# A change to a kernel

A Trainium2 kernel in raw Bass. Each change is traced through the code before it is run; then its result is given, and at the end why.

## The inputs

From the reference program:

~~~python
D_MODEL = 1024
BATCH = 1
SEQ = 512
DEPTH = 1
DEC_BATCH = 8
DEC_SEQ = 1
PAST_LEN = 4096
PAGE_SIZE = 128
N_META = 16
MLA_HEADS = 8
Q_LORA = 384
KV_LORA = 256
NOPE_DIM = 64
ROPE_DIM = 32
V_DIM = 64
ROPE_THETA = 10000.0
Q_BLOCK = 128
RET_HEADS = 4
RET_DK = 128
RET_DV = 128
RET_CHUNK = 128
D_FF = 2816
CONV_W = 3
LN_EPS = 1e-5
RMS_EPS = 1e-6
ALPHA = (2 * DEPTH) ** 0.25
BETA = (8 * DEPTH) ** -0.25
IN_SIZES = (Q_LORA, KV_LORA, ROPE_DIM, RET_HEADS * RET_DK, RET_HEADS * RET_DK, RET_HEADS * RET_DV, RET_HEADS * RET_DV, D_MODEL, D_MODEL)
N_IN = Q_LORA + KV_LORA + ROPE_DIM + 2 * RET_HEADS * RET_DK + 2 * RET_HEADS * RET_DV + 2 * D_MODEL
kernel_name = 'mla_retention_convffn_hybrid_step'
~~~

The reference program's inputs, by name, type and shape:

~~~text
x_prompt: float32 [1, 512, 1024]
x_sample: float32 [8, 1, 1024]
cache_kv_latent: float32 [1, 320, 128, 256]
cache_k_rope: float32 [1, 320, 128, 32]
state_retention: float32 [1, 8, 4, 128, 128]
state_ffn_conv: float32 [1, 8, 2, 2816]
page_table: int32 [8, 32]
meta_tokens: float32 [16, 1024]
ln0_g: float32 [1024]
ln0_b: float32 [1024]
w_in: float32 [1, 1024, 4768]
q_norm_g: float32 [1, 384]
kv_norm_g: float32 [1, 256]
w_uq: float32 [1, 384, 8, 96]
w_uk: float32 [1, 256, 8, 64]
w_uv: float32 [1, 256, 8, 64]
ret_gn_g: float32 [1, 512]
w_attn_out: float32 [1, 512, 1024]
w_ret_out: float32 [1, 512, 1024]
w_o: float32 [1, 1024, 1024]
ln1_g: float32 [1, 1024]
ln1_b: float32 [1, 1024]
w_ffn_in: float32 [1, 1024, 5632]
conv_w: float32 [1, 3, 2816]
conv_b: float32 [1, 2816]
w_ffn_out: float32 [1, 2816, 1024]
ln2_g: float32 [1, 1024]
ln2_b: float32 [1, 1024]
~~~

## The kernel

This version passes the check below. Parts that the changes do not touch are left out, as marked.

~~~python
from contextlib import ExitStack, contextmanager
import numpy as np
import concourse.bass as bass
from concourse import mybir
ALU = mybir.AluOpType
ACT = mybir.ActivationFunctionType
F32 = mybir.dt.float32
F32R = mybir.dt.float32r
I32 = mybir.dt.int32
AX = mybir.AxisListType.X
P = 128
D = 1024
KT = D // P
SEQ, META, DEC = 512, 16, 8
# ... lines 15 to 18 left out
HEADS, NOPE, ROPE, VD = 8, 64, 32, 64
QD_ = NOPE + ROPE
QL, KVL = 384, 256
RH, RD = 4, 128
# ... lines 23 to 26 left out
NCH = 8
# ... lines 28 to 34 left out
SLOT_W = 256
# ... lines 36 to 38 left out
def shape_constants():
# ... lines 40 to 46 left out
    rc, rs = rope_rows(RD // 2)
    mc, ms = rope_rows(ROPE // 2)
    c = {"ret_rope": np.stack([rc, rs], 1), "mla_rope": np.concatenate([mc, ms], 0)}
# ... lines 50 to 76 left out
    for g in range(4):
        for j in range(2 * HEADS):
            m[32 * g + j, 26 + HEADS * g + j % HEADS] = 1.0
    c["small"] = m
    return c
class Count:
    def __init__(self, sem, step=1, start=0):
        self.sem, self.step, self.n, self.term, self.inside = sem, step, start, 0, False
    def add(self, k=1):
        assert not k or not Count.looping or self.inside, f"not declared in the loop: {self.sem}"
        self.n += k
    def after(self, k=1):
        self.add(k)
        assert self.n > 0, f"a wait against zero: {self.sem}"
        return self.term + self.n * self.step
    looping = False
@contextmanager
def loop(eng, count, per):
    with eng.Fori(0, count) as i:
        begun = {}
        for c, k in per.items():
            begun[c], c.term, c.inside = c.n, i * (k * c.step), True
        Count.looping = True
        yield i
        Count.looping = False
        bad = {str(c.sem): (c.n - begun[c], k) for c, k in per.items() if c.n - begun[c] != k}
        assert not bad, f"counts per iteration differ (found, declared): {bad}"
    for c, k in per.items():
        c.n += (count - 1) * k
        c.term, c.inside = 0, False
def build(nc, ins, outs):
    ctx = ExitStack()
    with ctx:
# ... lines 110 to 124 left out
        WH = fixed("w_hi", [P, 2, 8, SLOT_W], F32R)
        WL = fixed("w_lo", [P, 2, 8, SLOT_W], F32R)
# ... lines 127 to 131 left out
        SMALL = fixed("small_consts", [P, 58])
# ... lines 133 to 137 left out
        QS = fixed("q_sample", [P, HEADS, DEC])
# ... lines 139 to 145 left out
        IDX = fixed("page_rows", [P, DEC, NCH + 1], I32)
        IDB = fixed("page_rows_now", [P, 2, NCH + 1], I32)
        CN8 = fixed("latent_new_T", [P, 2, DEC])
# ... lines 149 to 172 left out
        (CTOK, QN, CNT, MR, KRT, KRO, UQ, UK, TQ, QT, KTB, VB, UKT, SG), e2 = plan(
            32768, ("c_tok", [P, NT, KVL]), ("q_lat", [P, 3, COLS]), ("c_lat", [P, 2, COLS]),
            ("mla_rope", [P, COLS]), ("k_rope_T", [P, COLS]), ("k_rope_tok", [P, NT, ROPE]),
            ("w_uq", [P, 3, 2, P]), ("w_uk", [P, 2, P]), ("rope_tmp", [P, 2, COLS]), ("q_heads", [P, 2, COLS]),
            ("k_heads", [P, 2, COLS]), ("v_pair", [P, NT, P]), ("w_uk_T", [P, 2, 2, P]),
            ("gate_out", [P, 2, 2, COLS]))
        (QSQ, RIN), _ = plan(e2, ("lat_sq", [P, 3, COLS]), ("lat_rms", [P, COLS]))
        (EX, SD, PTS), e3 = plan(e2, ("probs", [P, 2, 528]), ("diag", [P, 2, P]), ("probs_T", [P, 2, NT, P]))
        (PGC,), _ = plan(0, ("pages_c", [P, 2, NPAGES, KVL]))
        (CTX, QAB, UV), _ = plan(e3, ("c_tok0", [T0, KVL]), ("q_abs", [P, 2, DEC, HEADS]), ("w_uv", [P, 2, 512]))
        assert PGC.shape[2] * KVL * 4 == 32768
        (PGR, RTT, SCB, PB, PHL, QRB, SSM, OL, SPART, OPART, QB), e4 = plan(
            65536, ("pages_r", [P, 2, NPAGES, ROPE]), ("rope_T", [P, NCH, P]),
            ("scores", [P, 2, 33, HEADS]), ("p_sample", [P, 2, 33, HEADS]), ("p_parts", [P, 32, 2 * HEADS], F32R),
            ("q_rope_blocks", [P, DEC, 4, HEADS]), ("sm", [P, 2, 40]), ("o_lat", [P, 2, HEADS, DEC]),
            ("score_parts", [P, 2, 512]), ("out_parts", [2 * HEADS, KVL]), ("q_parts", [P, 2, 224], F32R))
# ... lines 189 to 194 stand in the diff
            ("attn_lo", [P, 4, COLS], F32R), ("ret_hi", [P, 4, COLS], F32R), ("ret_lo", [P, 4, COLS], F32R),
            ("gates", [P, 2, 2, COLS]))
        YK = at("y_tok", 84000, [P, NT, D])
        assert e5 <= 84000
        XF1 = at("x1_feat", 0, [P, KT, COLS])
        GB1 = at("ln1_gb", 68608, [P, 2, D])
        NH = FFN_TILES[0]
        (FH, FL, AB, ACC, GL, HF), e6 = plan(
            0, ("ffn_hi", [P, NH, COLS], F32R), ("ffn_lo", [P, NH, COLS], F32R), ("a_rows", [P, 2, 2 + META + SEQ]),
            ("conv_acc", [P, 2, COLS]), ("gelu", [P, 2, COLS]), ("h_f32", [P, 2, COLS]))
        (GB2, CST), e7 = plan(e6, ("ln2_gb", [P, 2, D]), ("conv_out", [P, 3, P]))
        assert e7 <= 84000, e7
        assert KT * COLS * 4 == 2 * 4 * COLS * 4
        PS = ctx.enter_context(nc.psum_tensor("PS", [P, 8, 512], F32))
        def pair(p, lo=0, hi=P):
# ... lines 210 to 221 left out
        names = ("consts_landed consts2_landed vectors_T_ready stats_ready std_ready x_normed ln_turned x_hi_ready "
# ... lines 223 to 227 left out
                 "rope_pages0 rope_pages1 rope_turned rope_back chunk_turned ct_act ct_dve chunk_scored q_parts parts_back page_hi page_split p_hi p_split o_parts lat_turned s_full s_bank_free mx_ready mx_turned "
                 "dg_ready mx_spread shifted exp_s sum_ready sum_spread rs_ready pv_chunk pv_full olat_ready a_s_full "
# ... lines 230 to 234 left out
        s_pg = [[sem(f"pages_landed{j}_{c}") for c in range(NCH)] for j in range(2)]
        S = sems
# ... lines 237 to 256 left out
        def evac_cols(t):
            c0, r = tile_cols(t)
            return slice(c0, c0 + r), r
# ... lines 260 to 263 left out
        def _(sp):
# ... lines 265 to 268 left out
            def slot(par, parts, first=False):
                if not first:
                    sp.wait_ge(raw_free.sem, raw_free.after())
                for dst, src in parts:
                    sp.dma_start(dst, src).then_inc(s_win[par], 16)
            def cols_slot(n, w, c0, c1, nk=8, k0=0, first=False):
                par = n % 2
                slot(par, [(RAW[:, par, 0:nk, 0:P], w[:, k0:k0 + nk, bass.ds(c0, P)]),
# ... lines 277 to 298 left out
            sp.dma_start(SMALL[:], consts["small"].ap()).then_inc(c2, 16)
# ... lines 300 to 356 left out
            store(outs[2][0, 0, 0:META, :], CTX[DEC:T0, :])
            store(outs[2][0, 0, META:, :].rearrange("(t p) c -> p t c", p=P), CTOK[:, 1:NT, :])
            store(outs[6][0, :, 0, :], CTX[0:DEC, :])
# ... lines 360 to 428 left out
        def _(pool):
# ... lines 430 to 451 left out
            def chunk(par, c):
                nc.gpsimd.indirect_dma_start(
                    out=PGC[:, par, 4 * c:4 * c + 4, :].rearrange("p r c -> p (r c)"), out_offset=None,
                    in_=lat_rows, in_offset=bass.IndirectOffsetOnAxis(ap=IDB[:, par, c:c + 1], axis=0)
                ).then_inc(s_pg[par][c], 16)
            def rope_page(par):
                nc.gpsimd.indirect_dma_start(
                    out=PGR[:, par, :, :].rearrange("p r c -> p (r c)"), out_offset=None, in_=rope_rows,
                    in_offset=bass.IndirectOffsetOnAxis(ap=IDB[:, par, NCH:NCH + 1], axis=0)
# ... lines 461 to 464 left out
            for c in range(NCH):
# ... lines 466 to 473 left out
            for c in range(NCH):
                chunk(1, c)
            s_full, page_split = Count(S["s_full"]), Count(S["page_split"])
            with loop(pool, 3, {chain: 2, s_full: 2, page_split: 2 * NCH}) as i:
                for par in range(2):
                    pool.wait_ge(s_full.sem, s_full.after())
# ... lines 480 to 482 left out
                    for c in range(NCH):
                        pool.wait_ge(page_split.sem, page_split.after())
# ... lines 485 to 503 left out
        def _(act):
# ... lines 505 to 509 left out
            def hi(n, nk=8, first=False):
# ... lines 511 to 514 left out
                nc.scalar.activation(WH[:, par, 0:nk], RAW[:, par, 0:nk], ACT.Copy).then_inc(s_whi, 1)
            def to_features(dst, g0, b0, early_hi=None):
                for t in range(NT):
# ... lines 518 to 526 left out
                    nc.scalar.activation(XH[:, :, cols], dst[:, :, cols], ACT.Copy).then_inc(S["x_hi_ready"], 1)
# ... lines 528 to 537 left out
            def swap(scale):
                for lo in (0, 64):
                    ins_ = nc.scalar.activation(two(SW[lo:lo + 64, :]), pair(0, 64 - lo, 128 - lo), ACT.Copy,
                                                scale=scale)
                ins_.then_inc(S["swap_ready"], 1)
            def centred():
                act.wait_ge(fa[2].sem, fa[2].after())
                nc.scalar.activation(two(OC[:]), pair(2), ACT.Copy)
# ... lines 546 to 549 left out
            def ret_head(prev, n_next):
                if prev:
                    hi(1)
                act.wait_ge(fa[0].sem, fa[0].after())
                if prev:
# ... lines 555 to 557 left out
                nc.scalar.activation(two(RV[:]), pair(1), ACT.Copy).then_inc(s_free[1], 1)
                if prev:
# ... lines 560 to 563 left out
                if prev:
# ... lines 565 to 567 left out
                if prev:
# ... lines 569 to 584 left out
            nc.scalar.activation(two(QN[:, 0, :]), pair(0), ACT.Copy).then_inc(s_free[0], 1)
            act.wait_ge(done.sem, done.after())
            nc.scalar.activation(two(QN[:, 1, :]), pair(1), ACT.Copy).then_inc(s_free[1], 1)
            act.wait_ge(fa[0].sem, fa[0].after())
            nc.scalar.activation(two(QN[:, 2, :]), pair(0), ACT.Copy).then_inc(chain.sem, 1)
# ... lines 590 to 598 left out
            nc.scalar.activation(two(CNT[:, 0, :]), pair(0), ACT.Copy).then_inc(s_free[0], 1)
            act.wait_ge(done.sem, done.after())
            nc.scalar.activation(two(CNT[:, 1, :]), pair(1), ACT.Copy).then_inc(chain.sem, 1)
# ... lines 602 to 605 left out
            nc.scalar.activation(two(QSQ[:, 2, :]), pair(3), ACT.Sqrt, bias=EPS[:, 1:2], scale=1.0 / KVL
# ... lines 607 to 642 left out
            def probs_back(t):
                act.wait_ge(probs_turned.sem, probs_turned.after())
                r = tile_cols(t)[1]
                if t:
                    k = min(t, 3)
                    nc.scalar.activation(PTS[:, 0, 1:k + 1, :], PS[:, 4, P:(k + 1) * P].rearrange(
                        "p (k c) -> p k c", k=k), ACT.Copy)
                nc.scalar.activation(PTS[0:META, 0, 0, 0:r], PS[0:META, 4, 0:r], ACT.Copy).then_inc(S["pt_act"], 1)
# ... lines 651 to 663 left out
            with loop(act, 4, {landed[0]: 2, landed[1]: 2, reuse: 2, done: 2, gate_full: 6, stored[0]: 1,
                               stored[1]: 1, nmax: NT, probs_turned: NT, turn_free: 4}) as p:
                gate_pair(p)
            for j in range(2):
                act.wait_ge(stored[j].sem, stored[j].after(1))
            hi(N_MERGE + 1, 4)
            ct, scored, shifted = Count(S["chunk_turned"]), Count(S["chunk_scored"]), Count(S["shifted"])
            rope_t, exp_s, pv = Count(S["rope_turned"]), Count(S["exp_s"]), Count(S["pv_chunk"])
            def chunk_hi(c):
                act.wait_ge(ct.sem, ct.after())
                if c >= 2:
                    act.wait_ge(scored.sem, scored.after())
                j = c % 2
                nc.scalar.activation(CTH[:, j].rearrange("p a b -> p (a b)"),
                                     PS[:, 2 * j:2 * j + 2, :].rearrange("p a b -> p (a b)"), ACT.Copy
                                     ).then_inc(S["ct_act"], 1)
# ... lines 680 to 722 stand in the diff
            nc.scalar.activation(BH[:], BT[:], ACT.Copy).then_inc(S["ab_hi"], 1)
            m_added = Count(S["m_added"])
            def merge(jj, nk_next0, nk_next1):
                act.wait_ge(done.sem, done.after())
                hi(N_MERGE + 2, nk_next0)
                act.wait_ge(done.sem, done.after())
                hi(N_MERGE + 3, nk_next1)
                act.wait_ge(m_added.sem, m_added.after())
                nc.scalar.activation(MH[:, bass.ds(jj * 2, 2), :], GG[:, 0], ACT.Copy, scale=0.5
                                     ).then_inc(S["m_hi"], 1)
            with loop(act, 3, {landed[0]: 2, landed[1]: 2, reuse: 2, done: 2, m_added: 1}) as jj:
                merge(jj, 4, 4)
            merge(3, 8, 8)
            def out_pair(jj, more):
                act.wait_ge(fa[0].sem, fa[0].after())
                nc.scalar.activation(two(TT[:, bass.ds(jj * 4, 1), :].rearrange("p a c -> p (a c)")), pair(0),
                                     ACT.Copy).then_inc(s_free[0], 1)
                act.wait_ge(done.sem, done.after())
                nc.scalar.activation(two(TT[:, bass.ds(jj * 4 + 1, 1), :].rearrange("p a c -> p (a c)")), pair(1),
                                     ACT.Copy).then_inc(s_free[1], 1)
                hi(N_O)
                act.wait_ge(fa[2].sem, fa[2].after())
                nc.scalar.activation(two(TT[:, bass.ds(jj * 4 + 2, 1), :].rearrange("p a c -> p (a c)")), pair(2),
                                     ACT.Copy).then_inc(s_free[2], 1)
                act.wait_ge(done.sem, done.after())
                nc.scalar.activation(two(TT[:, bass.ds(jj * 4 + 3, 1), :].rearrange("p a c -> p (a c)")), pair(3),
                                     ACT.Copy).then_inc(s_free[3], 1)
# ... lines 750 to 757 left out
            def conv_start(m, f):
# ... lines 759 to 762 left out
                nc.scalar.activation(AB[:, m, 2:2 + HALF - DEC], PS[:, 2 * m, DEC:HALF], ACT.Copy)
                nc.scalar.activation(AB[:, m, 2 + HALF - DEC:], PS[:, 2 * m + 1, 0:HALF], ACT.Copy).then_inc(chain.sem, 1)
                chain.add()
                nc.scalar.activation(CSP[:, bass.ds(f, 1), :].rearrange("p a c -> p (a c)"),
                                     PS[:, 2 * m + 1, HALF - 2:HALF], ACT.Copy)
                nc.scalar.activation(css(f), PS[:, 2 * m, 0:DEC].rearrange("p (k r) -> p k r", k=2),
                                     ACT.Copy).then_inc(s_free[m], 1)
# ... lines 770 to 775 left out
            for part, nf in enumerate(FFN_TILES):
                f0 = sum(FFN_TILES[:part])
                def ffn_in_pair(i, next_a, next_b):
# ... lines 779 to 784 left out
                    for m in range(2):
                        act.wait_ge(h_ready.sem, h_ready.after())
                        nc.scalar.activation(FH[:, bass.ds(i * 2 + m, 1), :].rearrange("p a c -> p (a c)"), HF[:, m],
                                             ACT.Copy).then_inc(S["h_hi"], 1)
# ... lines 789 to 798 left out
                def out_cols(jj, hi_a, hi_b):
                    act.wait_ge(done.sem, done.after())
                    hi_a()
                    if not last:
                        act.wait_ge(fa[0].sem, fa[0].after())
                        nc.scalar.activation(two(TT[:, bass.ds(jj * 2, 1), :].rearrange("p a c -> p (a c)")), pair(0),
                                             ACT.Copy).then_inc(s_free[0], 1)
                    act.wait_ge(done.sem, done.after())
                    if not last:
                        nc.scalar.activation(two(TT[:, bass.ds(jj * 2 + 1, 1), :].rearrange("p a c -> p (a c)")),
                                             pair(1), ACT.Copy).then_inc(s_free[1], 1)
                    hi_b()
                per = {landed[0]: 2, landed[1]: 2, reuse: 2, done: 2}
                if not last:
                    per[fa[0]] = 1
                with loop(act, 3, per) as jj:
# ... lines 815 to 822 left out
        def _(dve):
# ... lines 824 to 828 left out
            def lo(n, nk=8):
                par = n % 2
                dve.wait_ge(whi.sem, whi.after())
                V.tensor_tensor(WL[:, par, 0:nk], RAW[:, par, 0:nk], WH[:, par, 0:nk].bitcast(F32), ALU.subtract
                                ).then_inc(s_wsplit, 1)
            def norm_tiles(x):
                for t in range(NT):
                    r = tile_cols(t)[1]
                    if x is XK:
# ... lines 838 to 886 left out
            def head_const(h, c0, n):
                return HC[:, bass.ds(h, 1), c0:c0 + n].rearrange("p a c -> p (a c)")
            C_KD, C_KD0, C_G1, C_GP = (2 * P + T0 + j for j in range(4))
            def outputs_back(h):
                dve.wait_ge(fd[3].sem, fd[3].after())
                V.tensor_copy(OT[:, DEC:T0], PS[:, 7, DEC:T0])
                V.tensor_copy(OT[:, T0:], PS[:, 6, :])
                dve.wait_ge(fd[2].sem, fd[2].after())
                dve.wait_ge(state_landed.sem, state_landed.after())
                V.scalar_tensor_tensor(ST[:].rearrange("p (a b) v -> p a (b v)", a=2),
                                       ST[:].rearrange("p (a b) v -> p a (b v)", a=2), head_const(h, C_G1, 1),
                                       PS[:, 4:6, :], ALU.mult, ALU.add).then_inc(S["sn_ready"], 1)
# ... lines 899 to 911 left out
            def ret_head(h, prev):
                if prev:
                    lo(1)
                rotate(RK[:], RD ** -0.5, S["k_feat"])
                if prev:
                    outputs_back(h - 1)
# ... lines 918 to 934 left out
                if prev:
# ... lines 936 to 939 left out
                if prev:
# ... lines 941 to 957 left out
            outputs_back(RH - 1)
            sample_back()
            for c in range(NCH):
                V.tensor_scalar(IDX[:, :, c], PTI[:], 32.0, SMALL[:, 25:26], ALU.mult, ALU.add)
            V.tensor_scalar(IDX[:, :, NCH], PTI[:], 4.0, SMALL[:, 24:25], ALU.mult, ALU.add).then_inc(chain.sem, 1)
            dve.wait_ge(chain.sem, chain.after())
            for c in range(1, NCH):
# ... lines 965 to 1003 left out
            V.tensor_copy(CN8[:], CNT[:, :, 0:DEC]).then_inc(S["lat_normed"], 1)
# ... lines 1005 to 1008 left out
            V.tensor_copy(CTX[:], PS[0:T0, 6, 0:KVL])
# ... lines 1010 to 1014 left out
            def softmax(t):
# ... lines 1016 to 1028 left out
                else:
                    V.tensor_tensor(SD[0:r, :, 0:META], diag[:, :, 0:META],
                                    SMALL[0:r, 0:META].unsqueeze(1).to_broadcast([r, 2, META]), ALU.add).then_inc(chain.sem, 1)
# ... lines 1032 to 1057 left out
            def attn_pair(p):
# ... lines 1059 to 1076 left out
                for ct in range(2):
                    last = V.tensor_copy(QAB[:, ct, :, bass.ds(p * 2, 2)].rearrange("p b h -> p h b"),
                                         PS[:, 6, 16 * ct:16 * ct + 16].rearrange("p (h b) -> p h b", h=2))
# ... lines 1080 to 1106 left out
            ct_a, s_full, page_hi = Count(S["ct_act"]), Count(S["s_full"]), Count(S["page_hi"])
            bank_free, mxt, mxs = Count(S["s_bank_free"]), Count(S["mx_turned"]), Count(S["mx_spread"])
            exp_s, sums, pv_full = Count(S["exp_s"]), Count(S["sum_spread"]), Count(S["pv_full"])
            p_hi, lat_turned = Count(S["p_hi"]), Count(S["lat_turned"])
            def split_query(b):
                q = QAB[:, :, bass.ds(b, 1), :].rearrange("p a b h -> p a (b h)")
                V.tensor_copy(QB[:, :, 96:96 + HEADS], q).then_inc(chain.sem, 1)
                dve.wait_ge(chain.sem, chain.after())
                V.tensor_tensor(QB[:, :, 96 + HEADS:96 + 2 * HEADS], q, QB[:, :, 96:96 + HEADS].bitcast(F32), ALU.subtract
                                ).then_inc(S["q_parts"], 1)
            def chunk_lo(c):
                dve.wait_ge(ct_a.sem, ct_a.after())
                j = c % 2
                V.tensor_tensor(CTL[:, j].rearrange("p a b -> p (a b)"),
                                PS[:, 2 * j:2 * j + 2, :].rearrange("p a b -> p (a b)"),
                                CTH[:, j].rearrange("p a b -> p (a b)").bitcast(F32), ALU.subtract
# ... lines 1123 to 1129 stand in the diff
                V.tensor_tensor(PHL[:, :, HEADS:2 * HEADS], PB[:, par, 0:NPAGES], PHL[:, :, 0:HEADS].bitcast(F32),
                                ALU.subtract).then_inc(S["p_split"], 1)
            def scores_back(par, b):
                dve.wait_ge(s_full.sem, s_full.after())
                V.tensor_copy(SCB[:, par, 0:32, :].rearrange("p k h -> p (k h)"), PS[:, 6, 0:256])
                V.tensor_scalar(SCB[0:DEC, par, 32, :], PS[0:DEC, 6, 256:264], SMALL[0:DEC, bass.ds(b + 16, 1)], None,
                                ALU.add).then_inc(S["s_bank_free"], 1)
                dve.wait_ge(bank_free.sem, bank_free.after())
                V.reduce_max(SSM[:, par, 0:8], SCB[:, par].rearrange("p k h -> p h k"), AX).then_inc(S["mx_ready"], 1)
            def max_rows(par):
                dve.wait_ge(mxt.sem, mxt.after())
                V.reduce_max(SSM[0:8, par, 8:9], PS[0:8, 7, 0:P], AX).then_inc(chain.sem, 1)
                dve.wait_ge(chain.sem, chain.after())
                V.tensor_scalar(SSM[0:8, par, 16:24], IDENT[0:8, 0:8], SSM[0:8, par, 8:9], None, ALU.mult
                                ).then_inc(S["dg_ready"], 1)
            def shift(par):
                dve.wait_ge(mxs.sem, mxs.after())
                V.tensor_tensor(SCB[:, par], SCB[:, par],
                                PS[:, 7, P:P + 8].unsqueeze(1).to_broadcast([P, 33, 8]), ALU.subtract
                                ).then_inc(S["shifted"], 1)
            def sum_rows(par):
                dve.wait_ge(exp_s.sem, exp_s.after())
                V.reduce_sum(SSM[:, par, 24:32], PB[:, par].rearrange("p k h -> p h k"), AX).then_inc(S["sum_ready"], 1)
            def inv_sum(par):
                dve.wait_ge(sums.sem, sums.after())
                V.reciprocal(SSM[:, par, 32:40], PS[:, 7, P + 8:P + 16]).then_inc(S["rs_ready"], 1)
                V.memset(SCB[:, par, 32, :], NEG).then_inc(chain.sem, 1)
                dve.wait_ge(chain.sem, chain.after())
# ... lines 1158 to 1199 stand in the diff
            for hh in range(2):
                last = V.tensor_copy(AT[64 * hh:64 * hh + 64, :, 0:DEC],
                                     PS[64 * hh:64 * hh + 64, 7, 0:64].rearrange("p (a c) -> p a c", a=4)
                                     [:, :, 8 * hh:8 * hh + 8])
            last.then_inc(S["a_done"], 1)
            ab = Count(S["ab_hi"])
            for hi_, lo_, full in ((AH, AL, AT), (BH, BL, BT)):
                dve.wait_ge(ab.sem, ab.after())
                V.tensor_tensor(lo_[:], full[:], hi_[:].bitcast(F32), ALU.subtract).then_inc(S["ab_split"], 1)
            gates, m_hi, m_added = Count(S["gates_back"], 16), Count(S["m_hi"]), Count(S["m_added"])
            done.n = N_MERGE
            def merge(jj, nk):
                dve.wait_ge(gates.sem, gates.after(2))
                dve.wait_ge(fd[0].sem, fd[0].after())
                V.scalar_tensor_tensor(two(GG[:, 0, 0]), two(GG[:, 0, 0]), 1.0, pair(0), ALU.add, ALU.mult
# ... lines 1215 to 1269 left out
            for part, nf in enumerate(FFN_TILES):
# ... lines 1271 to 1309 left out
                per = {whi: 2}
                if last_part:
                    per[fd[0]], per[done] = 1, 2
                with loop(dve, 3, per) as jj:
# ... lines 1314 to 1336 left out
        def _(pe):
# ... lines 1338 to 1340 left out
            def tile(par, m, nk, xh, xl, k0, p, done=None, start=True, stop=True, halves=(0, 1), banks=None):
                for k in range(nk):
                    for w, xs in ((WH, (xh, xl)), (WL, (xh,))):
                        for j, x in enumerate(xs):
                            for half in halves:
                                bank = 2 * p + half
                                last = T.matmul(PS[:, bank, 0:HALF], w[:, par, k, m * P:(m + 1) * P],
                                                x[:, k0 + k, half * HALF:(half + 1) * HALF],
                                                start=start and k == 0 and w is WH and j == 0,
                                                stop=stop and k == nk - 1 and w is WL)
                if done is not None:
# ... lines 1352 to 1428 left out
            def ret_head(prev):
                pe.wait_ge(split.sem, split.after())
                if not prev:
                    pe.wait_ge(free[0].sem, free[0].after())
                tile(0, 0, 8, XH, XL, 0, 0, s_fa[0])
                if prev:
# ... lines 1435 to 1439 left out
                if prev:
# ... lines 1441 to 1445 left out
                if prev:
# ... lines 1447 to 1455 left out
                if prev:
# ... lines 1457 to 1501 left out
            for t in range(1, NT):
                c, _ = evac_cols(t)
                for j in range(2):
                    at_ = (t - 1) % 2 * KVL + j * P
# ... lines 1506 to 1599 left out
                    last = weigh(t)
                last.then_inc(s_fd[1], 1)
                pe.sem_inc(s_free[2], 1)
                pe.sem_inc(s_free[3], 1)
                gate(7)
                pe.wait_ge(attn.sem, attn.after())
            pe.wait_ge(tok_out.sem, tok_out.after())
            pe.sem_inc(s_free[3], 1)
            with loop(pe, 4, {head_w: 7, free[2]: 3, free[3]: 3, split: 2, gate_free[0]: 4, gate_free[1]: 4, uk_T: 1,
                              q_heads: 1, probs: NT, pt_a: NT, pt_d: NT, attn: 1}) as p:
                attn_pair(p)
            pe.wait_ge(free[2].sem, free[2].after())
            pe.wait_ge(free[3].sem, free[3].after())
            pe.wait_ge(gate_free[0].sem, gate_free[0].after())
            pe.wait_ge(gate_free[1].sem, gate_free[1].after())
            pages = [[Count(s_pg[j][c], 16) for c in range(NCH)] for j in range(2)]
# ... lines 1616 to 1622 stand in the diff
                pe.wait_ge(rope_p[par].sem, rope_p[par].after())
                for c in range(NCH):
                    last = T.transpose(PS[:, 2 + c // 4, P * (c % 4):P * (c % 4 + 1)],
                                       PGR[:, par, 4 * c:4 * c + 4, :].rearrange("p r d -> p (r d)"), IDENT)
                last.then_inc(S["rope_turned"], 1)
            def turn_chunk(par, c):
                pe.wait_ge(pages[par][c].sem, pages[par][c].after())
                for ct in range(2):
                    for r in range(4):
                        last = T.transpose(PS[:, 2 * (c % 2) + ct, P * r:P * (r + 1)],
                                           PGC[:, par, 4 * c + r, ct * P:(ct + 1) * P], IDENT)
                last.then_inc(S["chunk_turned"], 1)
            def q_of(b, ct, n=P):
                return QAB[0:n, ct, bass.ds(b, 1), :].rearrange("p b h -> p (b h)")
            def score_chunk(c, b, wait_bank):
                pe.wait_ge(ct_a.sem, ct_a.after())
                pe.wait_ge(ct_d.sem, ct_d.after())
                if c == 0 and wait_bank:
                    pe.wait_ge(bank_free.sem, bank_free.after())
                T.matmul(PS[:, 6, 32 * c:32 * c + 32], RTT[:, c, :],
                         QRB[:, bass.ds(b, 1), :, :].rearrange("p b g h -> p (b g h)"), start=c == 0, stop=False,
                         skip_group_check=True)
                g = c % 4
                for ct in range(2):
                    for x in (CTH, CTL):
                        last = T.matmul(PS[:, 4 + c // 4, :], QB[:, ct, 96 - 32 * g:224 - 32 * g],
# ... lines 1649 to 1667 stand in the diff
            def max_spread(par):
                pe.wait_ge(dg.sem, dg.after())
                T.matmul(PS[:, 7, P:P + 8], ONES[0:8, :], SSM[0:8, par, 16:24], start=True, stop=True
                         ).then_inc(S["mx_spread"], 1)
            def sum_spread(par):
                pe.wait_ge(sums.sem, sums.after())
                T.matmul(PS[:, 7, P + 8:P + 16], ONES, SSM[:, par, 24:32], start=True, stop=True
                         ).then_inc(S["sum_spread"], 1)
# ... lines 1676 to 1730 stand in the diff
            sample_weigh(1)
            latent_turn()
            pe.wait_ge(olat.sem, olat.after())
            for p in range(4):
                for ct in range(2):
                    last = T.matmul(PS[:, 7, 16 * p:16 * p + 16], UV[:, ct, p * P:(p + 1) * P],
                                    OL[:, ct, 2 * p:2 * p + 2, :].rearrange("p h b -> p (h b)"),
                                    start=ct == 0, stop=ct == 1)
            last.then_inc(S["a_s_full"], 1)
            ab, m_added, m_split = Count(S["ab_split"]), Count(S["m_added"]), Count(S["m_split"])
            pe.wait_ge(ab.sem, ab.after(2))
            pe.sem_inc(s_free[0], 1)
            pe.sem_inc(s_free[1], 1)
            pe.sem_inc(s_free[2], 1)
            def merge():
                pe.wait_ge(split.sem, split.after())
                pe.wait_ge(free[0].sem, free[0].after())
                tile(N_MERGE % 2, 0, 4, AH, AL, 0, 0, s_fd[0])
                pe.wait_ge(free[1].sem, free[1].after())
                tile(N_MERGE % 2, 1, 4, AH, AL, 0, 1, s_done)
                pe.wait_ge(split.sem, split.after())
                pe.wait_ge(free[2].sem, free[2].after())
# ... lines 1753 to 1814 left out
_OUTS = [(1, SEQ, D), (DEC, 1, D), (1, 1, SEQ + META, KVL), (1, 1, SEQ + META, ROPE), (1, 1, RH, RD, RD),
         (1, 1, 2, DFF), (1, DEC, 1, KVL), (1, DEC, 1, ROPE), (1, DEC, RH, RD, RD), (1, DEC, 2, DFF)]
# ... lines 1817 to 1832 left out
~~~

## The check

Each version is built for the chip and then run in the instruction-level simulator with its race detector on. The run must end, and the outputs must be finite and agree with the reference within bounds. A version can fail by a data race, a semaphore race, a deadlock, NaN or inf, wrong values, a read of memory that it has not written, or a refusal by the build. The simulator fills memory that was never written with NaN and refuses most reads of bytes that still belong to an earlier tile. The race detector takes semaphore waits and drains, with what follows from them, as order. Queue order serves between TensorE's matmuls and transposes, except in the row-tile case below; on another engine it does not order a compute instruction's write after an earlier compute instruction's read, whatever the distance. It also counts as data races, when nothing orders them, two engines on one PSUM bank and 32-partition quadrant, reads included; two matmuls from different row tiles of one tiling mode into one bank and quadrant; and two Pool instructions in which different Q7 cores both read or both write the same 16 partitions, the cores being counted from each operand's start partition. A wait on an engine's compute instruction covers its earlier compute instructions. Most reads of SBUF or PSUM bytes last written under another tensor's name are refused, padding included.

## Change 1, to the kernel above

~~~diff
--- before.py
+++ after.py
@@ -189,6 +189,8 @@
         CTH, CTL, PGH, PGL = (nc.alloc_sbuf_tensor_at(name, [P, 2, 4, KVL], F32R, offset=base + j * 2 * 4 * KVL * 4)
                               for j, name in enumerate(("pages_T_hi", "pages_T_lo", "pages_hi", "pages_lo")))
         assert 4 * 2 * 4 * KVL * 4 <= 2 * KT * COLS * 4
+        PHI = [PGH[:, 0], PGH[:, 1], WH[:, 0, 4:8, :], WH[:, 1, 4:8, :]]
+        PLO = [PGL[:, 0], PGL[:, 1], WL[:, 0, 4:8, :], WL[:, 1, 4:8, :]]
         assert e4 <= e3
         (MH, ML, AH, AL, BH, BL, GG), e5 = plan(
             0, ("m_hi", [P, KT, COLS], F32R), ("m_lo", [P, KT, COLS], F32R), ("attn_hi", [P, 4, COLS], F32R),
@@ -680,43 +682,58 @@
             def exp_sample(par):
                 act.wait_ge(shifted.sem, shifted.after())
                 nc.scalar.activation(PB[:, par], SCB[:, par], ACT.Exp, scale=SCALE).then_inc(S["exp_s"], 1)
+            def probs_hi(par):
                 act.wait_ge(exp_s.sem, exp_s.after())
                 nc.scalar.activation(PHL[:, :, 0:HEADS], PB[:, par, 0:NPAGES], ACT.Copy).then_inc(S["p_hi"], 1)
             def page_hi(par, c):
-                if c >= 2:
+                if c >= 4:
                     act.wait_ge(pv.sem, pv.after())
-                nc.scalar.activation(PGH[:, c % 2], PGC[:, par, 4 * c:4 * c + 4, :], ACT.Copy
+                nc.scalar.activation(PHI[c % 4], PGC[:, par, 4 * c:4 * c + 4, :], ACT.Copy
                                      ).then_inc(S["page_hi"], 1)
             def parts_back(a):
                 nc.scalar.activation(SPART[:, a, :], PS[:, 4 + a, :], ACT.Copy).then_inc(S["parts_back"], 1)
-            def scores_act(prev):
+            def rope_back():
                 act.wait_ge(rope_t.sem, rope_t.after())
                 nc.scalar.activation(RTT[:].rearrange("p c s -> p (c s)"),
                                      PS[:, 2:4, :].rearrange("p a b -> p (a b)"), ACT.Copy
                                      ).then_inc(S["rope_back"], 1)
-                for c in range(NCH):
+            def sample_act(prev, more=True):
+                for c in range(2, NCH):
                     chunk_hi(c)
-                    if c == 3 and prev is not None:
-                        exp_sample(prev)
+                    if prev is not None:
+                        if c < 6:
+                            page_hi(prev, c - 2)
+                        if c == 6:
+                            exp_sample(prev)
                     if c == 5:
                         parts_back(0)
-                    if c >= 6 and prev is not None:
-                        page_hi(prev, c - 6)
+                if prev is not None:
+                    probs_hi(prev)
                 act.wait_ge(scored.sem, scored.after(2))
                 parts_back(1)
-            def weigh_act(par, c0=2):
-                for c in range(c0, NCH):
-                    page_hi(par, c)
-                act.wait_ge(pv.sem, pv.after(2))
-            scores_act(None)
-            scores_act(0)
-            weigh_act(0)
+                if more:
+                    chunk_hi(0)
+                    rope_back()
+                if prev is not None:
+                    for c in range(4, NCH):
+                        if c == 7 and more:
+                            chunk_hi(1)
+                        page_hi(prev, c)
+                    act.wait_ge(pv.sem, pv.after(4))
+                else:
+                    chunk_hi(1)
+            chunk_hi(0)
+            rope_back()
+            chunk_hi(1)
+            sample_act(None)
             with loop(act, 3, {ct: 2 * NCH, scored: 2 * NCH, shifted: 2, rope_t: 2, exp_s: 2, pv: 2 * NCH}):
                 for par in range(2):
-                    scores_act(1 - par)
-                    weigh_act(1 - par)
+                    sample_act(par)
+            sample_act(0, False)
             exp_sample(1)
-            weigh_act(1, 0)
+            probs_hi(1)
+            for c in range(NCH):
+                page_hi(1, c)
             a_done = Count(S["a_done"])
             act.wait_ge(a_done.sem, a_done.after())
             nc.scalar.activation(AH[:], AT[:], ACT.Copy).then_inc(S["ab_hi"], 1)
@@ -1123,7 +1140,7 @@
                                 ).then_inc(S["ct_dve"], 1)
             def page_lo(par, c):
                 dve.wait_ge(page_hi.sem, page_hi.after())
-                V.tensor_tensor(PGL[:, c % 2], PGC[:, par, 4 * c:4 * c + 4, :], PGH[:, c % 2].bitcast(F32),
+                V.tensor_tensor(PLO[c % 4], PGC[:, par, 4 * c:4 * c + 4, :], PHI[c % 4].bitcast(F32),
                                 ALU.subtract).then_inc(S["page_split"], 1)
             def probs_lo(par):
                 dve.wait_ge(p_hi.sem, p_hi.after())
@@ -1158,42 +1175,53 @@
             def latent_out(par, b):
                 dve.wait_ge(lat_turned.sem, lat_turned.after())
                 V.tensor_tensor(OL[:, :, :, bass.ds(b, 1)].rearrange("p a h b -> p a (h b)"),
-                                PS[:, 7, 256:272].rearrange("p (a h) -> p a h", a=2),
+                                PS[:, 7, 144:160].rearrange("p (a h) -> p a h", a=2),
                                 SSM[:, par, 32:40].unsqueeze(1).to_broadcast([P, 2, 8]), ALU.mult
                                 ).then_inc(S["olat_ready"], 1)
-            def scores_dve(par, b, prev, before=None):
-                split_query(b)
-                for c in range(NCH):
+            def outputs_back():
+                dve.wait_ge(pv_full.sem, pv_full.after())
+                V.tensor_copy(OPART[:], PS[0:2 * HEADS, 7, 256:256 + KVL]).then_inc(S["o_parts"], 1)
+            def sample_dve(par, b, prev, more=True):
+                for c in range(2, NCH):
                     chunk_lo(c)
-                    if c == 0 and before is not None:
-                        latent_out(par, before)
                     if prev is not None:
-                        {1: max_rows, 3: shift, 5: sum_rows, 6: inv_sum}.get(c, lambda q: None)(prev)
-                        if c == 4:
-                            probs_lo(prev)
-                        if c >= 6:
-                            page_lo(prev, c - 6)
+                        if c < 6:
+                            page_lo(prev, c - 2)
+                        {3: max_rows, 5: shift, 7: sum_rows}.get(c, lambda q: None)(prev)
+                if prev is not None:
+                    probs_lo(prev)
+                if more:
+                    chunk_lo(0)
                 scores_back(par, b)
-            def weigh_dve(par, c0=2):
-                for c in range(c0, NCH):
-                    page_lo(par, c)
-                dve.wait_ge(pv_full.sem, pv_full.after())
-                V.tensor_copy(OPART[:], PS[0:2 * HEADS, 4, 0:KVL]).then_inc(S["o_parts"], 1)
-            scores_dve(0, 0, None)
-            scores_dve(1, 1, 0)
-            weigh_dve(0)
+                if more:
+                    split_query(b + 1)
+                if prev is not None:
+                    inv_sum(prev)
+                    for c in range(4, NCH):
+                        if c == 7 and more:
+                            chunk_lo(1)
+                        page_lo(prev, c)
+                    outputs_back()
+                    latent_out(prev, b - 1)
+                else:
+                    chunk_lo(1)
+            split_query(0)
+            chunk_lo(0)
+            chunk_lo(1)
+            sample_dve(0, 0, None)
             with loop(dve, 3, {chain: 6, ct_a: 2 * NCH, page_hi: 2 * NCH, mxt: 2, mxs: 2, exp_s: 2, sums: 2, s_full: 2,
                                bank_free: 2, pv_full: 2, p_hi: 2, lat_turned: 2}) as i:
                 for par in range(2):
-                    scores_dve(par, i * 2 + (2 + par), 1 - par, i * 2 + par)
-                    weigh_dve(1 - par)
-            latent_out(0, DEC - 2)
+                    sample_dve(1 - par, i * 2 + (1 + par), par)
+            sample_dve(1, DEC - 1, 0, False)
             max_rows(1)
             shift(1)
+            sum_rows(1)
             probs_lo(1)
-            sum_rows(1)
             inv_sum(1)
-            weigh_dve(1, 0)
+            for c in range(NCH):
+                page_lo(1, c)
+            outputs_back()
             latent_out(1, DEC - 1)
             a_full = Count(S["a_s_full"])
             dve.wait_ge(a_full.sem, a_full.after())
@@ -1616,7 +1644,7 @@
             rope_p = [Count(S[f"rope_pages{j}"], 16) for j in range(2)]
             ct_a, ct_d, bank_free = Count(S["ct_act"]), Count(S["ct_dve"]), Count(S["s_bank_free"])
             mx, dg, sums, rs = Count(S["mx_ready"]), Count(S["dg_ready"]), Count(S["sum_ready"]), Count(S["rs_ready"])
-            exp_s, olat = Count(S["exp_s"]), Count(S["olat_ready"])
+            olat = Count(S["olat_ready"])
             qrb = Count(S["qrb_ready"])
             pe.wait_ge(qrb.sem, qrb.after())
             def turn_rope(par):
@@ -1649,19 +1677,19 @@
                                         x[:, c % 2].rearrange("p a b -> p (a b)")[:, 512 * ct:512 * ct + 512],
                                         start=g == 0 and ct == 0 and x is CTH, stop=g == 3 and ct == 1 and x is CTL)
                 last.then_inc(S["chunk_scored"], 1)
-            def add_parts():
-                pe.wait_ge(parts.sem, parts.after(2))
-                for a in range(2):
-                    for r in range(4):
-                        out = PS[:, 6, 0:256].rearrange("p (a g r h) -> p a r g h", a=2, g=4, r=4)[:, a, r]
-                        T.matmul(out, SPART[:, a, P * r:P * (r + 1)], SMALL[:, 26:58], start=False,
-                                 stop=a == 1 and r == 3, skip_group_check=True)
+            def add_parts(a):
+                pe.wait_ge(parts.sem, parts.after())
+                for r in range(4):
+                    out = PS[:, 6, 0:256].rearrange("p (a g r h) -> p a r g h", a=2, g=4, r=4)[:, a, r]
+                    last = T.matmul(out, SPART[:, a, P * r:P * (r + 1)], SMALL[:, 26:58], start=False,
+                                    stop=a == 1 and r == 3, skip_group_check=True)
+                return last
             def score_new(b):
                 out = PS[0:DEC, 6, 256:264]
                 for ct in range(2):
-                    T.matmul(out, CN8[:, ct, :], q_of(b, ct), start=ct == 0, stop=False)
+                    T.matmul(out, CN8[:, ct, :], q_of(b, ct), start=False, stop=False, skip_group_check=True)
                 T.matmul(out, KR8[:], QRB[:, bass.ds(b, 1), 0, :].rearrange("p b h -> p (b h)"),
-                         start=False, stop=True).then_inc(S["s_full"], 1)
+                         start=False, stop=True, skip_group_check=True)
             def max_turn(par):
                 pe.wait_ge(mx.sem, mx.after())
                 T.transpose(PS[0:8, 7, 0:P], SSM[:, par, 0:8], IDENT).then_inc(S["mx_turned"], 1)
@@ -1676,55 +1704,69 @@
             def latent_turn():
                 pe.wait_ge(o_parts.sem, o_parts.after())
                 for ct in range(2):
-                    last = T.matmul(PS[:, 7, 256 + 8 * ct:264 + 8 * ct], OPART[:, ct * P:(ct + 1) * P],
+                    last = T.matmul(PS[:, 7, 144 + 8 * ct:152 + 8 * ct], OPART[:, ct * P:(ct + 1) * P],
                                     SMALL[0:2 * HEADS, 26:26 + HEADS], start=True, stop=True)
                 last.then_inc(S["lat_turned"], 1)
-            def sample_scores(par, b, prev, before=False):
-                turn_rope(par)
-                turn_chunk(par, 0)
-                if before:
-                    latent_turn()
+            def sample_weigh(par, midway=None):
+                pe.wait_ge(p_split.sem, p_split.after())
+                pe.wait_ge(rs.sem, rs.after())
+                out = PS[0:2 * HEADS, 7, 256:256 + KVL]
+                for c in range(NCH):
+                    if c == 3 and midway:
+                        midway()
+                    pe.wait_ge(page_split.sem, page_split.after())
+                    for r in range(4):
+                        for x in (PHI, PLO):
+                            last = T.matmul(out, PHL[:, 4 * c + r, :], x[c % 4][:, r, :],
+                                            start=c == 0 and r == 0 and x is PHI, stop=False, skip_group_check=True)
+                    last.then_inc(S["pv_chunk"], 1)
+                T.matmul(PS[0:HEADS, 7, 256:256 + KVL], PB[0:DEC, par, 32, :], CTX[0:DEC, :], start=False, stop=True,
+                         skip_group_check=True).then_inc(S["pv_full"], 1)
+            def second_turn(par):
                 pe.wait_ge(rope_back.sem, rope_back.after())
+                turn_chunk(par, 1)
+            def first_scores(b, wait_bank):
                 pe.wait_ge(q_parts.sem, q_parts.after())
-                for c in range(NCH):
+                score_chunk(0, b, wait_bank)
+            def sample(par, b, prev, more=True):
+                for c in range(1, NCH):
                     if c + 1 < NCH:
                         turn_chunk(par, c + 1)
-                    score_chunk(c, b, prev is not None)
-                    if c == 0 and before:
-                        pe.wait_ge(olat.sem, olat.after())
+                    else:
+                        add_parts(0)
+                    score_chunk(c, b, False)
                     if prev is not None:
-                        {1: max_turn, 3: max_spread, 5: sum_spread}.get(c, lambda q: None)(prev)
-                add_parts()
+                        {2: max_turn, 4: max_spread}.get(c, lambda q: None)(prev)
                 score_new(b)
-            def sample_weigh(par):
-                pe.wait_ge(exp_s.sem, exp_s.after())
-                pe.wait_ge(p_split.sem, p_split.after())
-                pe.wait_ge(rs.sem, rs.after())
-                out = PS[0:2 * HEADS, 4, 0:KVL]
-                for c in range(NCH):
-                    pe.wait_ge(page_split.sem, page_split.after())
-                    for r in range(4):
-                        for x in (PGH, PGL):
-                            last = T.matmul(out, PHL[:, 4 * c + r, :], x[:, c % 2, r, :],
-                                            start=c == 0 and r == 0 and x is PGH, stop=False, skip_group_check=True)
-                    last.then_inc(S["pv_chunk"], 1)
-                T.matmul(PS[0:HEADS, 4, 0:KVL], PB[0:DEC, par, 32, :], CTX[0:DEC, :], start=False, stop=True,
-                         skip_group_check=True).then_inc(S["pv_full"], 1)
+                if more:
+                    turn_chunk(1 - par, 0)
+                    turn_rope(1 - par)
+                add_parts(1).then_inc(S["s_full"], 1)
+                if prev is not None:
+                    sum_spread(prev)
+                    sample_weigh(prev, (lambda: second_turn(1 - par)) if more else None)
+                elif more:
+                    second_turn(1 - par)
+                if more:
+                    first_scores(b + 1, True)
+                if prev is not None:
+                    latent_turn()
             rope_back, q_parts, parts = Count(S["rope_back"]), Count(S["q_parts"]), Count(S["parts_back"])
             o_parts, page_split, p_split = Count(S["o_parts"]), Count(S["page_split"]), Count(S["p_split"])
-            sample_scores(0, 0, None)
-            sample_scores(1, 1, 0)
-            sample_weigh(0)
-            per = {ct_a: 2 * NCH, ct_d: 2 * NCH, bank_free: 2, mx: 2, dg: 2, sums: 2, exp_s: 2, rs: 2, olat: 2,
+            turn_chunk(0, 0)
+            turn_rope(0)
+            second_turn(0)
+            first_scores(0, False)
+            sample(0, 0, None)
+            per = {ct_a: 2 * NCH, ct_d: 2 * NCH, bank_free: 2, mx: 2, dg: 2, sums: 2, rs: 2,
                    rope_p[0]: 1, rope_p[1]: 1, rope_back: 2, q_parts: 2, parts: 4, o_parts: 2, p_split: 2,
                    page_split: 2 * NCH}
             per.update({pages[j][c]: 1 for j in range(2) for c in range(NCH)})
             with loop(pe, 3, per) as i:
                 for par in range(2):
-                    sample_scores(par, i * 2 + (2 + par), 1 - par, True)
-                    sample_weigh(1 - par)
-            latent_turn()
-            pe.wait_ge(olat.sem, olat.after())
+                    sample(1 - par, i * 2 + (1 + par), par)
+            sample(1, DEC - 1, 0, False)
+            pe.wait_ge(olat.sem, olat.after(DEC - 1))
             max_turn(1)
             max_spread(1)
             sum_spread(1)
~~~

### Trace

1. The hunks in order.
- `PHI`/`PLO`: page parts get four slots, two of them in `WH`/`WL` rows 4:8.
- ACT: `probs_hi` split off, `page_hi` four deep, `sample_act` reordered so chunks 0 and 1 of the next sample are split in the current one.
- DVE: `PLO`, latent columns 144:160, `outputs_back` from bank 7, `sample_dve`.
- PE: `add_parts(a)` in two calls, `score_new` with `start=False`, weighing into bank 7 columns 256:512, `sample`, the `olat` wait moved out of the loop, `exp_s` wait removed.

2. Shapes and legality of the new slots. `WH` is `[P, 2, 8, SLOT_W]` with `SLOT_W = 256` in F32R, so `WH[:, 0, 4:8, :]` is [128,4,256], the shape of `PGH[:, 0]`. `x[c % 4][:, r, :]` is [128,256]; `x is PHI` gives one start. The name stays `w_hi`, so no foreign-name read arises.

3. Are `WH` rows 4:8 live during decode? The windows waiting for the merge are read by `tile(N_MERGE % 2, 0, 4, AH, AL, ...)`, k 0..3 only, and `hi(N_MERGE + 1, 4)` fills rows 0:4. The matching `lo` lines are left out, but decode itself calls no `lo`. Earlier PE and DVE uses precede the first `page_hi(0, 2)`: ACT has by then waited on `chunk_scored`, and PE had waited on `ct_dve`. The later `hi(N_MERGE + 2)` follows `a_done`. No overlap shows.

4. Counts per sample.
- ACT: ct 8 (chunks 2..7, then 0, 1); scored 6+2; pv 4+4; rope_t, exp_s, shifted 1 each.
- DVE: chain 3 (split_query, max_rows, inv_sum); ct_a 8; page_hi 8; others 1.
- PE: ct 7+1; parts 2; page_split 8; bank_free, mx, dg, sums, rs, q_parts, o_parts, p_split, rope_back 1 each.
- Page semaphores: body b=1 takes par 1 chunks 2..7 and par 0 chunks 0, 1; body b=2 mirrors it, so each gets 1.
All match the `per` dictionaries doubled.
`olat` starts at 0; `olat.after(DEC - 1)` asks for 7, and 6 in the loop plus 1 from the tail give 7; the last wait asks for 8.

5. Indices. The loop gives b = i*2+1+par with parity 1-par: (1,par 1,prev 0), (2,0,1), ... (6,0,1); the tail does (7,1,0). `split_query(b + 1)` reaches 7 and `latent_out(prev, b - 1)` covers 0..6, then 7. Gathers per parity: one plus three, four waits each.

6. Is bank 7 ever touched by two engines at once? `max_rows` ends before `dg_ready`, for which `max_spread` waits; `shift` before `sum_ready`, for which `sum_spread` waits; `inv_sum` reads 136:144 before `rs_ready`, for which `sample_weigh` waits; `outputs_back` before `o_parts`, for which `latent_turn` waits. `latent_out` remains: `max_turn` waits on `mx`, raised in `scores_back` BEFORE `latent_out`, so `mx` does not help. But `max_turn` comes after `score_chunk(2)`, whose `ct_d` wait needs `chunk_lo(2)`, issued on DVE after `latent_out`. `score_chunk(1)` alone would not have served, since `chunk_lo(1)` precedes it. For the last sample the `olat` wait of 7 does it.

7. Written bits in bank 7. The weighing group starts once and no other bank 7 matmul lies inside it: `midway` turns chunk 1 into banks 2, 3. `latent_turn` comes after `first_scores`, with the group already copied out.

8. Bank 6: does `score_new` without start add onto the last sample's 256:264? `score_chunk(0)` has `start=c == 0` with 128 output partitions; the Trainium skill's PSUM page says this clears the bits of the whole 2 KiB bank over the written quadrants. The first `score_new` matmul therefore overwrites and the rest add. `add_parts(0)` precedes `score_chunk(7)` and touches columns of chunks 0..3, already written; chunk 7's columns are still clear and get overwritten. `add_parts(1)` comes last and carries `s_full`, so DVE sees everything. The next start waits for `bank_free`.

9. `SPART` and banks 4, 5. `parts_back(0)` follows `chunk_hi(5)`, whose scored wait is the fourth, chunk 3: bank 4 is complete. `parts_back(1)` follows all eight. PE rewrites bank 4 in `first_scores`, after both parts waits.

10. Banks 0..3, `RTT`, `CTH`. `turn_chunk(1 - par, 0)` rewrites banks 0, 1 after `score_chunk(6)` waited for both readers; `turn_rope` takes 2, 3 after `score_chunk(7)`; `second_turn` waits `rope_back`. ACT rewrites `RTT` and `CTH[:, 0]` only after `scored.after(2)`. `CTL` follows through `ct_a`.

11. Page slots and probabilities. `page_hi(prev, 0..3)` follows the previous `pv.after(4)`; `page_hi(4)` waits for pv chunk 0. `page_lo` waits for `page_hi`, inheriting it. `PHL` is rewritten by `probs_hi` after that same pv wait. PE lost its `exp_s` wait: `p_split` follows `p_hi`, which ACT raises after the exp, so `PB[0:DEC, par, 32]` is covered. Rewriting `PB` two samples on waits `shifted`, behind DVE's `pv_full` wait.

12. Same-engine write after read on DVE: `latent_out` reads `SSM[:, par, 32:40]`, and `inv_sum` rewrites it two samples on. In between DVE waits `mxt`, after a PE wait on `chunk_lo(2)`, a later DVE instruction. Ordered. `QB` is rewritten after `s_full`, past all score matmuls.

13. Deadlock run, sample 1 (prev 0). PE scores 1, 2, turns max; DVE `max_rows` at c=3; PE spreads after chunk 4; DVE shifts at c=5; ACT exps at c=6, then chunk 7; DVE sums at c=7. ACT `probs_hi`, waits scored, `parts_back(1)`, `chunk_hi(0)`, `rope_back`. PE had `turn_chunk(0, 0)`, which needs the gather released by `page_lo(0, 0)` at DVE c=2: already done. DVE `probs_lo`, `chunk_lo(0)`, `scores_back`, `inv_sum`; PE weighs 0..2, turns chunk 1 before weighing 3; ACT does pages 4..6 on pv 1..3, `chunk_hi(1)`, page 7 on pv 4. DVE follows that order; PE needs page 4 only after 3. `first_scores` needs `q_parts` and `bank_free`, both earlier on DVE than `outputs_back`. No cycle. The tail drops the lookahead on all three engines alike.

14. Pool. `s_full` now comes after the next chunk 0 and rope are turned; those rope pages were released by the previous `s_full`, so nothing waits on itself. The index updates between are left out, but all gathers of that parity have been waited for by then.

15. Weighing. No fault appears. The riskiest new access is `max_turn` writing bank 7 after `latent_out` without an `olat` wait; `pe.wait_ge(ct_d.sem, ct_d.after())` in `score_chunk(2)` closes it. Second is `score_new` with `start=False`, closed by `start=c == 0`. What remains is the unseen lines around the weight windows. A pass is the forecast.

Verdict before the run: it passes the check (chance of passing: 84 in 100).

### Result

The version passed the check.

## Why change 1 passed

A near version failed with a data race:

~~~text
PsumBankConflict: PSUM bank conflict (core 0): DVE READ(PS) and the earlier PE WRITE(PS) both use PSUM bank 7, partitions 0-31, and nothing orders them: the earlier instruction is PE instruction #4008 and engine DVE is only synchronized with PE instructions through #4007.
Prior Instruction I-5896 :  PE Matmult wait:S[mx_ready]>=8 out=[dt.float32@PS_set+3584:[[4096, 8], [1, 128]]] in=[dt.float32@square_consts_57_set:[[640, 128], [1, 128]], dt.float32@sm_131_set+40:[[80, 128], [1, 8]]] start_tensor_calc=True stop_tensor_calc=True is_transpose=True tile_size=(128, 32) tile_position=(0, 0)  update:S[mx_turned]++1
[cut]
~~~

From that version to this one:

~~~diff
--- before.py
+++ after.py
@@ -1688,7 +1688,7 @@
                 out = PS[0:DEC, 6, 256:264]
                 for ct in range(2):
-                    T.matmul(out, CN8[:, ct, :], q_of(b, ct), start=ct == 0, stop=False)
+                    T.matmul(out, CN8[:, ct, :], q_of(b, ct), start=False, stop=False, skip_group_check=True)
                 T.matmul(out, KR8[:], QRB[:, bass.ds(b, 1), 0, :].rearrange("p b h -> p (b h)"),
-                         start=False, stop=True)
+                         start=False, stop=True, skip_group_check=True)
             def max_turn(par):
                 pe.wait_ge(mx.sem, mx.after())
@@ -1767,4 +1767,5 @@
                     sample(1 - par, i * 2 + (1 + par), par)
             sample(1, DEC - 1, 0, False)
+            pe.wait_ge(olat.sem, olat.after(DEC - 1))
             max_turn(1)
             max_spread(1)
@@ -1772,5 +1773,5 @@
             sample_weigh(1)
             latent_turn()
-            pe.wait_ge(olat.sem, olat.after(DEC))
+            pe.wait_ge(olat.sem, olat.after())
             for p in range(4):
                 for ct in range(2):
~~~

The easiest place to break is bank 7 after `latent_turn()`. DVE's `latent_out` reads `PS[:, 7, 144:160]`, and the next PE write there is the transpose in `max_turn`. That transpose waits only for `mx_ready`, which `scores_back` raises before `latent_out`. In the steady samples `score_chunk(2)` stands between them: its `ct_d` wait needs `chunk_lo(2)`, issued on DVE after `latent_out`.

The tail has no further chunks. `sample(1, DEC - 1, 0, False)` runs straight into `max_turn(1)`, so only `pe.wait_ge(olat.sem, olat.after(DEC - 1))` orders the pair. It asks for 7: six latents from the loop and one from the tail sample.

The near version lacked this wait. Its message names I-5896, a transpose waiting `S[mx_ready]>=8`, which is the eighth and last sample, against a DVE read of bank 7. The read is not named; likely it is `latent_out(0, DEC - 2)`. The rule on one bank and quadrant comes from the check and the message, and the PSUM page agrees.

The near version also had `start=ct == 0` in `score_new`. By the PSUM page this clears the bits of bank 6 on partitions 0-31, so `add_parts(1)` would overwrite rope scores there. The near version's message reports only the race, so no run shown here tests that. `start=False` avoids it.

On a chip. No chip run of this version is shown, and a pass in the simulator leaves that open.

The trace in hindsight. The forecast was right. Step 6 decided it: it saw that `mx` does not cover `latent_out`, that `score_chunk(2)` orders the steady samples while `score_chunk(1)` would not, and that the last sample needs "the `olat` wait of 7". The near version's message confirms the last point. Step 8 closed the other line that differs, `start=False`, by the bank-wide clear.

Recounted: 6 + 1 latents give 7, then 8; `ct` 8, `pv` 4 + 4 and `chain` 3 per sample.

Steps 3, 13 and 14 rest in part on left-out lines: the weight window filled before decode, and which gathers Pool issues after its `page_split` and `s_full` waits. The pass settles these doubts for the simulator only.

To carry over. When a software pipeline drops a per-step wait because a later stage's wait orders the same pair, check the tail, where that later stage is missing. When a matmul moves between two additions into one PSUM bank, check that its `start` does not clear the bits that the second addition needs.
